# A change to a kernel

A Trainium2 kernel in raw Bass for eight cores. Each change is traced through the code before it is run; then its result is given, and at the end why.

## The inputs

From the reference program:

~~~python
D_MODEL = 1024
BATCH = 8
SEQ = 2048
DEPTH = 1
DEC_BATCH = 128
DEC_SEQ = 1
PAST_LEN = 16384
PAGE_SIZE = 128
D_A = D_MODEL
G_A = 8
D_B = D_MODEL
G_B = 8
DG_B = D_B // G_B
CHUNK = 128
CONV_W = 3
D_FF = 2816
P_DIM = 256
N_IN = 3 * D_A + 2 * D_B + 2 * D_MODEL
EPS = 1e-6
kernel_name = "hybrid_shortconv_gmlp_convffn_step"
def setup_inputs(seed: int = 0) -> dict:
    key = jax.random.key(seed)
    ks = jax.random.split(key, 24)
    f32 = jnp.float32
    def nrm(k, shape, scale):
        return jax.random.normal(k, shape, f32) * scale
    def gain(k, shape):
        return 1.0 + 0.05 * jax.random.normal(k, shape, f32)
    return {
        "x_prompt": nrm(ks[0], (BATCH, SEQ, D_MODEL), 1.0),
        "x_sample": nrm(ks[1], (DEC_BATCH, DEC_SEQ, D_MODEL), 1.0),
        "p_prompt": nrm(ks[2], (DEPTH, BATCH, SEQ, P_DIM), 1.0),
        "p_sample": nrm(ks[3], (DEPTH, DEC_BATCH, DEC_SEQ, P_DIM), 1.0),
        "state_conv_a": nrm(ks[4], (DEPTH, DEC_BATCH, CONV_W - 1, D_A), 1.0),
        "state_conv_ffn": nrm(ks[5], (DEPTH, DEC_BATCH, CONV_W - 1, 2 * D_FF), 1.0),
        "g_mix": gain(ks[6], (DEPTH, D_MODEL)),
        "w_in": nrm(ks[7], (DEPTH, D_MODEL, N_IN), D_MODEL ** -0.5),
        "w_conv_a": nrm(ks[8], (DEPTH, CONV_W, D_A), CONV_W ** -0.5),
        "w_out_a": nrm(ks[9], (DEPTH, D_A, D_MODEL), D_A ** -0.5),
        "g_v": gain(ks[10], (DEPTH, D_B)),
        "w_spatial": nrm(ks[11], (DEPTH, G_B, CHUNK, CHUNK), CHUNK ** -0.5),
        "b_spatial": 1.0 + 0.05 * jax.random.normal(ks[12], (DEPTH, G_B, CHUNK), f32),
        "w_out_b": nrm(ks[13], (DEPTH, D_B, D_MODEL), D_B ** -0.5),
        "w_o": nrm(ks[14], (DEPTH, D_MODEL, D_MODEL), 0.5 * D_MODEL ** -0.5),
        "g_ffn": gain(ks[15], (DEPTH, D_MODEL)),
        "w_up": nrm(ks[16], (DEPTH, D_MODEL, 2 * D_FF), D_MODEL ** -0.5),
        "w_conv_ffn": nrm(ks[17], (DEPTH, CONV_W, 2 * D_FF), CONV_W ** -0.5),
        "w_down": nrm(ks[18], (DEPTH, D_FF, D_MODEL), 0.5 * D_FF ** -0.5),
        "g_ple": gain(ks[19], (DEPTH, D_MODEL)),
        "w_ple_gate": nrm(ks[20], (DEPTH, D_MODEL, D_MODEL), D_MODEL ** -0.5),
        "w_ple": nrm(ks[21], (DEPTH, P_DIM, D_MODEL), P_DIM ** -0.5),
        "g_final": gain(ks[22], (D_MODEL,)),
    }
~~~

## The kernel

This version passes the check below. Parts that the changes do not touch are left out, as marked.

~~~python
import contextlib
import itertools
import numpy as np
import concourse.bass as bass
import concourse.mybir as mybir
from concourse.bass_utils import run_bass_kernel_spmd
F32 = mybir.dt.float32
BF16 = mybir.dt.bfloat16
AF = mybir.ActivationFunctionType
ALU = mybir.AluOpType
D = 1024
SEQ = 2048
NS = 16
# ... lines 14 to 16 left out
EPS = 1e-6
NCORES = 8
TT = 1040
# ... lines 20 to 44 left out
ITEMS = slab_items()
ITEM_W = {"w256": 256, "w512": 512, "ple": 1024}
ITEM_OFF = list(itertools.accumulate([128 * nk * ITEM_W[kind] for kind, _, _, nk, _ in ITEMS], initial=0))
NWPK = ITEM_OFF[-1]
class Sig:
    def __init__(self, book, name, step):
        self.sem, self.book, self.name, self.step, self.n = book.es.enter_context(book.nc.semaphore(name)), book, name, step, 0
    def up(self, *key):
        self.n += self.step
        self.book.counted[(self.name,) + key] = self.n
        return self.step
    def at(self, *key):
        return self.book.count((self.name,) + key)
# ... lines 58 to 60 left out
    def sig(self, name):
        return Sig(self, name, 1)
    def dma(self, name):
        return Sig(self, name, 16)
# ... lines 65 to 68 left out
        self.n, self.i, self.held, self.now, self.of, self.before = n, 0, set(), {}, {}, {}
    def fixed(self, name, s, n=1):
        self.of[name] = s
        self.before[name] = [self.now.get(b) for b in range(s, s + n)]
        for b in range(s, s + n):
            self.now[b] = name
    def half(self, name, s, k):
        self.of[name] = s
        self.before.setdefault(name, [None, None])[k] = self.now.get(s + k)
        self.now[s + k] = name
    def turn(self, name, n=1, hold=False):
        s = self.i % self.n
        while s + n > self.n or any(b in self.held for b in range(s, s + n)):
            s = (s + 1) % self.n
        self.i = (s + n) % self.n
        if hold:
            self.held.add(s)
        self.fixed(name, s, n)
    def let(self, name):
        self.held.discard(self.of[name])
# ... lines 89 to 95 left out
def up_order(p, cp):
# ... lines 97 to 103 left out
        return [(0, "a", 0), (0, "a", 1), (0, "b", 0), (0, "b", 1), "E0", "S0", (1, "a", 0), (1, "a", 1), (1, "b", 0), (1, "b", 1), "E1", "S1"]
# ... lines 105 to 112 stand in the diff
        for j in range(8):
# ... lines 114 to 136 left out
        if p == 1:
# ... lines 138 to 144 stand in the diff
            s.turn(("tg", p, t))
            if p == 1 and t == 3:
# ... lines 147 to 165 stand in the diff
        for t in range(8):
            s.turn(("n1", p, t), hold=True)
# ... lines 168 to 182 left out
            s.turn(("ss", 2))
# ... lines 184 to 200 stand in the diff
            s.turn(("yl", 0))
            s.turn(("yl", 1))
# ... lines 203 to 226 stand in the diff
            for what in "xcb":
# ... lines 228 to 260 left out
        for half in range(2):
# ... lines 262 to 270 left out
        for t in range(8):
            s.fixed(("g", p, t), 2 * (q % 3), 2)
            s.fixed(("e", p, t), 2 * ((q + 1) % 3), 2)
# ... lines 274 to 281 stand in the diff
                s.fixed(("n", 3), 7)
        if p == 0:
            v(1, 0, 8)
# ... lines 285 to 292 stand in the diff
def plan_ring():
    place, now, ptr = [], {}, 0
    for i, (kind, _, _, _, _) in enumerate(ITEMS + ITEMS):
# ... lines 296 to 308 left out
WIDES, ROWS, BANKS, PLACE, STAT = plan_wides(), plan_rows(), plan_banks(), plan_ring(), plan_stats()
class Items:
    def __init__(self):
# ... lines 312 to 317 left out
        self.up = [[next(n) for _ in range(2)] for _ in range(11)]
        self.dn = [[next(n) for _ in range(3)] for _ in range(2)]
        self.g = [next(n) for _ in range(2)]
# ... lines 321 to 329 stand in the diff
def build(known):
    nc = bass.Bass("TRN2", target_bir_lowering=False)
    def din(name, shape):
# ... lines 333 to 339 stand in the diff
    g_v = din("g_v", [D]); g_ffn = din("g_ffn", [D]); g_ple = din("g_ple", [D]); g_final = din("g_final", [D])
    wpk_d = din("wpk", [NWPK])
# ... lines 342 to 347 left out
    with es:
        def sb(name, shape, dt):
            return es.enter_context(nc.sbuf_tensor("s_" + name, list(shape), dt))
        h = sb("h", [128, 8, D], F32)
        hs = sb("hs", [128, 8, NS], F32)
        xn = sb("xn", [128, 8, TT], BF16)
# ... lines 354 to 357 left out
        us = R1[:, 9216 + 8 * TT:9216 + 16 * TT].rearrange("p (k t) -> p k t", k=8)
# ... lines 359 to 361 left out
        xst = [R1f[:, top - D:top]] + [R1f[:, 4608 + (t - 1) * D:4608 + t * D] for t in range(1, 8)]
# ... lines 363 to 366 left out
        idb = sb("idb", [128, 128], BF16)
        ones = sb("ones", [128, 128], BF16)
# ... lines 369 to 378 left out
        sfT = sb("sfT", [128, NS, 2, 44], F32)
        sacca = sb("sacca", [128, 8, NS], F32)
# ... lines 381 to 386 stand in the diff
        xnbs = [sb(f"xnb{i}", [128, 1024], BF16) for i in range(6)]
# ... lines 388 to 391 left out
        sig, dma = book.sig, book.dma
# ... lines 393 to 411 stand in the diff
        st_ca, st_cas, st_cf, st_cfs, st_ys = dma("st_ca"), dma("st_cas"), dma("st_cf"), dma("st_cfs"), dma("st_ys")
        st_yl = [dma("st_yl0"), dma("st_yl1")]
        def gcols(gi):
            return cols1[:, gi * 8:gi * 8 + 8]
# ... lines 416 to 419 left out
        def wide(*name):
            return wides[WIDES.of[name]]
        def row(*name):
            return xnbs[ROWS.of[name]]
        def bank(name, k=0):
            s = BANKS.of[name] + k
            return PS[:, s * 512:(s + 1) * 512]
# ... lines 427 to 429 left out
        def ss(name, rows=128):
            return st_ss[0:rows, STAT[name]:STAT[name] + 1]
        def rr(name, rows=128):
            return st_r[0:rows, STAT[name]:STAT[name] + 1]
        def item(p, i):
            kind, _, _, nk, _ = ITEMS[i]
            s, n, _ = PLACE[p * NIT + i]
            flat = ring[:, s:s + n, :].rearrange("p a b -> p (a b)")[:, 0:nk * ITEM_W[kind]]
            return flat.rearrange("p (k n) -> p k n", k=nk), flat
        def landed(p, i):
            s = l_w[PLACE[p * NIT + i][0]]
            return s.sem, s.at(p, i)
        def item_done(p, i):
# ... lines 443 to 460 left out
                    return (pe_ds, (half, q)) if p and q < 2 else (pe_dn, (p, half, 7, q))
# ... lines 462 to 469 stand in the diff
                return [(d_ab, a + (len(blocks_of(a[0])) - 1,))]
# ... lines 471 to 491 left out
        def row_done(name):
            kind, a = name[0], name[1:]
            if kind in ("v", "y", "yl"):
# ... lines 495 to 504 stand in the diff
        def bank_done(name):
# ... lines 506 to 513 stand in the diff
            if kind == "u":
# ... lines 515 to 542 left out
        def freed(plan, done, name, k=None):
            former = plan.before[name] if k is None else plan.before[name][k:k + 1]
            out = {}
            for use in former:
                for s, key in done(use) if use is not None else []:
                    out[s.name] = (s.sem, max(s.at(*key), out.get(s.name, (None, 0))[1]))
            return list(out.values())
        def pe_program(e):
            def group(out, pairs, start=True, stop=True):
                n = len(pairs)
                for k, (lhsT, rhs) in enumerate(pairs):
                    ins = e.matmul(out, lhsT=lhsT, rhs=rhs, start=start and k == 0, stop=stop and k == n - 1)
                return ins
            def turn_tile(name, src):
                pzb = bank(name).bitcast(BF16)
                for sem, n in freed(BANKS, bank_done, name):
                    e.wait_ge(sem, n)
                for k in range(8):
                    ins = e.transpose(out=pzb[:, k * 128:(k + 1) * 128], in_=src[:, k * 128:(k + 1) * 128], identity=idb[:, :])
                ins.then_inc(pe_tp.sem, pe_tp.up(*name))
            def value(p, half, t):
                wv, _ = item(p, IT.v[half])
                rows = NS if t == 8 else 128
# ... lines 566 to 572 stand in the diff
                e.wait_ge(a_ss.sem, a_ss.at(which))
                for sem, n in freed(BANKS, bank_done, ("n", which)):
# ... lines 575 to 592 stand in the diff
                blocks = blocks_of(p)
                nb = len(blocks)
                for jp in range(4):
                    for u in range(2):
                        j = 2 * jp + u
                        for w, what in enumerate("xcb"):
                            wv, _ = item(p, IT.mix[jp][w])
# ... lines 600 to 605 stand in the diff
                for jp in range(4):
                    wu, _ = item(p, IT.u[jp])
                    e.wait_ge(*landed(p, IT.u[jp]))
# ... lines 609 to 676 left out
                            turn_tile(("tp1", p, t), row("n1", p, t))
# ... lines 678 to 685 left out
                            for sem, v in freed(BANKS, bank_done, ("us", c)):
# ... lines 687 to 702 left out
                                        e.wait_ge(d_ev.sem, d_ev.at("tp1", p, t))
                            for sem, v in freed(BANKS, bank_done, ("up", p, c, ab_), q):
# ... lines 705 to 746 left out
                for t in range(8):
# ... lines 748 to 750 left out
                    for op, half in ((0, 0), (1, 0), (0, 1), (1, 1)) if last else ((0, 0), (0, 1), (1, 0), (1, 1)):
# ... lines 752 to 757 left out
                        else:
                            if t == 0 and half == 0:
                                e.wait_ge(*landed(p, IT.ple))
                                e.wait_ge(l_p.sem, l_p.at(p))
                            for sem, v in freed(BANKS, bank_done, ("e", p, t), half):
# ... lines 763 to 771 stand in the diff
                        for sem, v in freed(BANKS, bank_done, ("is",)):
                            e.wait_ge(sem, v)
                        pz = bank(("is",))
# ... lines 775 to 777 left out
                        ins.then_inc(pe_is.sem, pe_is.up())
                    if p == 1 and t == 4:
                        sample_sums(3)
                if p == 0:
# ... lines 782 to 796 stand in the diff
        def act_program(e):
            def square(src, junk, name, rows=128):
                e.activation(out=junk, in_=src, func=AF.Square, scale=1.0 / 32.0, accum_out=ss(name, rows)).then_inc(a_sq.sem, a_sq.up(*name))
            def norm_square(name, src):
                for sem, v in freed(ROWS, row_done, name):
                    e.wait_ge(sem, v)
                square(src, row(*name)[:, :], name)
            def sample_square(which):
                for sem, v in freed(ROWS, row_done, ("ss", which)):
                    e.wait_ge(sem, v)
                sq3 = row("ss", which)[:, 0:8 * NS].rearrange("p (k s) -> p k s", k=8)
# ... lines 808 to 816 stand in the diff
                    e.wait_ge(a_v.sem, a_v.at(p, 1, t))
                    square(vn3[0:rows, t, :], row("v", p, t)[0:rows, :], ("v", p, t), rows)
# ... lines 819 to 827 stand in the diff
            for p in range(2):
# ... lines 829 to 877 left out
                            e.copy(out=dst, in_=bank(("us", c))[:, 0:2 * NS].rearrange("p (a s) -> p a s", a=2)).then_inc(a_us.sem, a_us.up(c))
# ... lines 879 to 896 left out
                for half in range(2):
                    for grp in range(2):
                        for q in range(3):
                            if q == 2 and half == 1:
                                for t in range(grp * 4, grp * 4 + 4):
                                    e.wait_ge(d_hd.sem, d_hd.at(p, 1, t))
                                    norm_square(("n2", p, t), h[:, t, :])
# ... lines 904 to 909 stand in the diff
                def out_square(t):
                    for sem, v in freed(ROWS, row_done, ("y", p, t)):
# ... lines 912 to 914 left out
# ... lines 915 to 926 stand in the diff
# ... lines 927 to 941 left out
                    e.wait_ge(pe_g.sem, pe_g.at(p, t, 1))
# ... lines 943 to 952 stand in the diff
                        e.wait_ge(pe_is.sem, pe_is.at())
                        e.activation(out=wide("st")[:, 0:128], in_=bank(("is",))[:, 0:128], func=AF.Tanh, scale=0.5).then_inc(a_ist.sem, a_ist.up())
# ... lines 955 to 966 stand in the diff
                        value(1, 1, t)
        def dve_program(e):
            def turned(name, gi, tile):
                e.wait_ge(pe_tp.sem, pe_tp.at(*name))
                e.tensor_tensor(out=xn[:, :, tile * 128:(tile + 1) * 128], in0=bank(name).bitcast(BF16).rearrange("p (k t) -> p k t", k=8),
                                in1=bc_last(gcols(gi), 128), op=ALU.mult).then_inc(d_ev.sem, d_ev.up(*name))
            def norm_row(name, src, gains=None):
                e.wait_ge(g_r.sem, g_r.at(*name))
                out = row(*name)[:, :]
                if gains is None:
                    e.tensor_scalar_mul(out=out, in0=src, scalar1=rr(name)).then_inc(d_row.sem, d_row.up(*name))
                else:
                    e.scalar_tensor_tensor(out=out, in0=src, scalar=rr(name), in1=gbc[:, :], op0=ALU.mult, op1=ALU.mult).then_inc(
                        d_row.sem, d_row.up(*name))
# ... lines 981 to 996 left out
            def sample_norm(which, gi, out=None):
# ... lines 998 to 1001 left out
                e.tensor_tensor(out=t3, in0=hs[:, :, :], in1=bc_mid(rsS[:, 1, :], 8), op=ALU.mult).then_inc(d_fin.sem, d_fin.up(which, 0))
                e.wait_ge(d_fin.sem, d_fin.at(which, 0))
                e.tensor_tensor(out=t3 if out is None else out, in0=t3, in1=bc_last(gcols(gi), NS), op=ALU.mult).then_inc(
# ... lines 1005 to 1022 stand in the diff
                for j in range(8):
                    tx, cx = wide("tx", p, j), wide("cx", p, j)
                    for sem, v in freed(WIDES, wide_done, ("cx", p, j)):
# ... lines 1026 to 1089 left out
                for i in range(8):
                    for bi, (c0, n) in enumerate(blocks):
                        ta = wide("ta", p, i, bi)
                        for w, (gate, what) in enumerate((("ga", "ya"), ("gb", "yb"))):
                            th = ta[:, w * 512:w * 512 + n]
                            e.wait_ge(a_tanh.sem, a_tanh.at(p, i, bi, gate))
                            e.wait_ge(pe_gate.sem, pe_gate.at(p, i, bi, what))
                            e.scalar_tensor_tensor(out=th, in0=th, scalar=1.0, in1=bank(("gate", p, i, bi, what))[:, 0:n],
# ... lines 1098 to 1105 stand in the diff
                        e.wait_ge(l_gain.sem, l_gain.at("ffn", p))
# ... lines 1107 to 1187 left out
                def out_scale(t):
                    tg = wide("tg", p, t)
                    e.wait_ge(g_r.sem, g_r.at("y", p, t))
                    if p == 0 and t == 0:
# ... lines 1192 to 1197 stand in the diff
                        for half in range(2):
                            hc = slice(half * 512, (half + 1) * 512)
                            e.wait_ge(a_it.sem, a_it.at(p, t, half))
# ... lines 1201 to 1224 left out
                    elif p == 1 and t == 6:
# ... lines 1226 to 1233 stand in the diff
                        tg = wide("st")[:, 0:128]
                        e.wait_ge(a_ist.sem, a_ist.at())
                        e.scalar_tensor_tensor(out=tg, in0=tg, scalar=1.0, in1=bank(("is",))[:, 128:256], op0=ALU.add, op1=ALU.mult).then_inc(
# ... lines 1237 to 1241 left out
                    if p == 1 and t == 5:
# ... lines 1243 to 1252 stand in the diff
            gone = set()
            def load_items():
# ... lines 1255 to 1270 left out
            def power(name, eps, rows=128):
                e.wait_ge(a_sq.sem, a_sq.at(*name))
                e.tensor_tensor(out=ss(name, rows), in0=ss(name, rows), in1=epsc[0:rows, eps:eps + 1], op=ALU.add).then_inc(g_eps.sem, g_eps.up(*name))
                e.wait_ge(g_eps.sem, g_eps.at(*name))
                e.tensor_tensor(out=rr(name, rows), in0=ss(name, rows), in1=mhalf[0:rows, 0:1], op=ALU.pow).then_inc(g_r.sem, g_r.up(*name))
            def sample_power(which):
                e.wait_ge(d_rs.sem, d_rs.at(which))
                e.tensor_tensor(out=rsS[:, 1, :], in0=rsS[:, 0, :], in1=mhalf[:, :], op=ALU.pow).then_inc(g_rs.sem, g_rs.up(which))
# ... lines 1279 to 1293 stand in the diff
                power(("v", 0, t), 0)
            release(0, *IT.v)
            for p in range(2):
# ... lines 1297 to 1353 left out
                for half in range(2):
                    for grp in range(2):
                        for q in range(3):
# ... lines 1357 to 1359 left out
                            if p == 0 and half == 0 and (grp, q) == (1, 0):
# ... lines 1361 to 1366 stand in the diff
                        release(p, *IT.g, IT.ple)
# ... lines 1368 to 1383 left out
                    if p == 0 or t < 4:
                        e.wait_ge(d_im.sem, d_im.at(p, t, 1))
                        e.tensor_tensor(out=tg[:, 0:D], in0=tg[:, 0:D], in1=h[:, t, :], op=ALU.add).then_inc(g_ia.sem, g_ia.up(p, t))
                    if p == 0 and t > 0:
                        power(("y", p, t - 1), 1)
# ... lines 1389 to 1400 stand in the diff
                    load_items()
# ... lines 1402 to 1404 left out
        def sp_program(e):
# ... lines 1406 to 1414 stand in the diff
                e.wait_ge(d_row.sem, d_row.at(*name))
                e.dma_start_transpose(out=xn[:, :, tile * 128:(tile + 1) * 128], in_=row(*name)[:, :]).then_inc(l_tr[tile].sem, l_tr[tile].up(*name))
# ... lines 1417 to 1438 stand in the diff
            for sem, v in freed(WIDES, wide_done, ("tri",)):
                e.wait_ge(sem, v)
            e.dma_start(out=wide("tri")[:, 0:128], in_=tri_d[:, :]).then_inc(l_tri.sem, l_tri.up())
            e.dma_start(out=bbcw[:, :], in_=b_spatial.rearrange("j t -> (j t)").partition_broadcast(128)).then_inc(l_bb.sem, l_bb.up())
            e.dma_start(out=saT[:].rearrange("p s r j -> p (s r j)"), in_=sa_d[:, :]).then_inc(l_sa.sem, l_sa.up())
# ... lines 1444 to 1449 stand in the diff
                    put(("ob", 8), cvs_d[:, :], wide("ob", 8)[0:NS, 0:D])
# ... lines 1451 to 1462 left out
                if p == 1:
                    e.wait_ge(a_carry.sem, a_carry.at(p, 43))
# ... lines 1465 to 1479 stand in the diff
                if p == 0:
# ... lines 1481 to 1509 left out
    _, known = build(None)
    nc, _ = build(known)
# ... lines 1512 to 1518 left out
def make_in_maps(x_prompt, x_sample, p_prompt, p_sample, state_conv_a, state_conv_ffn,
# ... lines 1520 to 1535 left out
    for c in range(NCORES):
# ... lines 1537 to 1542 stand in the diff
        d["sa"] = f(by(state_conv_a[0, sl])); d["sf"] = f(by(state_conv_ffn[0, sl]))
# ... lines 1544 to 1566 left out
~~~

## The check

Each version is built for the chip and then run in the instruction-level simulator with its race detector on. The run must end, and the outputs must be finite and agree with the reference within bounds. A version can fail by a data race, a semaphore race, a deadlock, NaN or inf, wrong values, a read of memory that it has not written, or a refusal by the build. The simulator fills memory that was never written with NaN and refuses most reads of bytes that still belong to an earlier tile.

## Change 1, to the kernel above

~~~diff
--- before.py
+++ after.py
@@ -105,8 +105,6 @@
     return [(0, "a", 0), (0, "a", 1), (0, "b", 0), (0, "b", 1), "E0", (1, "a", 0), (1, "a", 1), (1, "b", 0), (1, "b", 1), "E1"]
 def plan_wides():
     s = Slots(8)
-    for t in range(8):
-        s.turn(("hj", t))
     s.turn(("ws",), hold=True)
     s.turn(("tri",), hold=True)
     for p in range(2):
@@ -138,7 +136,10 @@
             s.turn(("sc", 0))
             s.turn(("sc", 1))
         else:
+            for t in range(8):
+                s.turn(("xr", t))
             s.turn(("sn", 0))
+            s.turn(("rb",), hold=True)
         for t in range(8):
             if p == 1 and t == 1:
                 s.turn(("sn", 2))
@@ -147,19 +148,13 @@
                 s.turn(("st",))
             if p == 1 and t == 4:
                 s.turn(("sn", 3))
+        if p == 0:
+            s.let(("rb",))
     return s
 def plan_rows():
     s = Slots(6)
-    s.turn(("n0", 0), hold=True)
-    s.turn(("n0", 1), hold=True)
-    s.let(("n0", 0))
-    s.let(("n0", 1))
-    s.turn(("n0", 2), hold=True)
-    for t in range(8):
-        if t + 3 < 8:
-            s.turn(("n0", t + 3), hold=True)
-        if t + 2 < 8:
-            s.let(("n0", t + 2))
+    for k in range(8):
+        s.turn(("q0", k))
     for t in range(8):
         s.turn(("v", 0, t))
     for p in range(2):
@@ -184,17 +179,10 @@
         for t in range(8):
             if t > 0:
                 s.turn(("y", p, t - 1))
-            if p == 0 and t > 0:
-                s.turn(("nx", t - 1), hold=True)
-            if p == 0 and t > 2:
-                s.let(("nx", t - 3))
             if p == 1 and t == 3:
                 s.turn(("ss", 3))
         if p == 0:
-            s.turn(("nx", 7), hold=True)
             s.turn(("y", 0, 7))
-            for t in (5, 6, 7):
-                s.let(("nx", t))
             for t in v_tiles(1, 1):
                 s.turn(("v", 1, t))
         else:
@@ -203,24 +191,20 @@
     return s
 def plan_banks():
     s = Slots(8)
-    n_tp = 0
     n_v = 0
-    def tp(name):
-        nonlocal n_tp
-        n_tp += 1
-        s.fixed(name, 6 + n_tp % 2)
     def v(p, half, t):
         nonlocal n_v
         s.fixed(("v", p, half, t), n_v % 6)
         n_v += 1
-    tp(("tp0", 0))
-    tp(("tp0", 1))
-    for t in range(8):
-        v(0, 0, t)
-        if t + 2 < 8:
-            tp(("tp0", t + 2))
-    for t in range(8):
-        v(0, 1, t)
+    for t in range(6):
+        s.fixed(("v", 0, 0, t), t)
+    s.fixed(("st",), 6)
+    s.fixed(("v", 0, 0, 6), 7)
+    s.fixed(("v", 0, 0, 7), 0)
+    s.fixed(("bc", 0), 6)
+    s.fixed(("bc", 1), 1)
+    for t, b in enumerate((2, 3, 4, 5, 7, 0, 2, 3)):
+        s.fixed(("v", 0, 1, t), b)
     for p in range(2):
         nb = len(blocks_of(p))
         for j in range(8):
@@ -274,8 +258,6 @@
             q += 2
             if p == 1 and t == 1:
                 s.fixed(("n", 2), 7)
-            if p == 0 and t > 2:
-                tp(("tpx", t - 3))
             if p == 1 and t == 3:
                 s.fixed(("is",), 7)
             if p == 1 and t == 4:
@@ -285,8 +267,6 @@
             v(1, 0, 0)
             for t in range(1, 8):
                 v(1, 0, t)
-                if t in (1, 3, 4):
-                    tp(("tpx", {1: 5, 3: 6, 4: 7}[t]))
             for t in v_tiles(1, 1):
                 v(1, 1, t)
     return s
@@ -321,9 +301,13 @@
         self.ple = next(n)
 IT = Items()
 NIT = len(ITEMS)
+NEXT_STATS = {(0, 1, 0): (0, 1), (0, 1, 1): (2, 3), (0, 1, 2): (4, 5), (1, 0, 0): (6, 7)}
 def bc_mid(ap, reps):
     p = [list(x) for x in ap.ap]
     return bass.AP(ap.tensor, ap.offset, [p[0], [0, reps], p[1]])
+def bc_col(ap):
+    p = [list(x) for x in ap.ap]
+    return bass.AP(ap.tensor, ap.offset, [p[0], [0, 128]])
 def bc_last(ap, reps):
     p = [list(x) for x in ap.ap]
     return bass.AP(ap.tensor, ap.offset, [p[0], p[1], [0, reps]])
@@ -333,7 +317,8 @@
         return nc.dram_tensor(name, list(shape), F32, kind="ExternalInput").ap()
     def dout(name, shape):
         return nc.dram_tensor(name, list(shape), F32, kind="ExternalOutput").ap()
-    x_d = din("x", [SEQ, D])
+    x_d = din("x", [SEQ, D]); xt_d = din("xt", [2, 128, 8, 1024])
+    scr_d = nc.dram_tensor("scr", [1024], F32, kind="Internal").ap()
     xs_d = din("xs", [128, 8 * NS]); p_d = din("p", [128, 2, SEQ]); ps_d = din("ps", [128, 2, NS])
     sa_d = din("sa", [128, NS * 2 * 8]); sf_d = din("sf", [128, NS * 2 * 44])
     cst_d = din("cst", [128, NCST]); tri_d = din("tri", [128, 128])
@@ -381,6 +366,7 @@
         saccf = sb("saccf", [128, 44, NS], F32)
         st_ss = sb("st_ss", [128, 96], F32)
         st_r = sb("st_r", [128, 96], F32)
+        hilo = sb("hilo", [128, 2, 8], BF16)
         mhalf = sb("mhalf", [128, NS], F32)
         epsc = sb("epsc", [128, 2], F32)
         rsS = sb("rsS", [128, 2, NS], F32)
@@ -393,19 +379,24 @@
         pe_tp, pe_v, pe_mix, pe_u, pe_sp, pe_sd = sig("pe_tp"), sig("pe_v"), sig("pe_mix"), sig("pe_u"), sig("pe_sp"), sig("pe_sd")
         pe_gate, pe_o, pe_os, pe_n, pe_up, pe_us = sig("pe_gate"), sig("pe_o"), sig("pe_os"), sig("pe_n"), sig("pe_up"), sig("pe_us")
         pe_dn, pe_ds, pe_g, pe_e, pe_is = sig("pe_dn"), sig("pe_ds"), sig("pe_g"), sig("pe_e"), sig("pe_is")
+        pe_st, pe_bc = sig("pe_st"), sig("pe_bc")
         a_sq, a_v, a_x, a_tap0, a_u, a_tanh = sig("a_sq"), sig("a_v"), sig("a_x"), sig("a_tap0"), sig("a_u"), sig("a_tanh")
         a_tap2, a_carry, a_gelu, a_us, a_ss, a_gs = sig("a_tap2"), sig("a_carry"), sig("a_gelu"), sig("a_us"), sig("a_ss"), sig("a_gs")
-        a_it, a_ist, a_nx = sig("a_it"), sig("a_ist"), sig("a_nx")
+        a_it, a_ist, a_q = sig("a_it"), sig("a_ist"), sig("a_q")
         d_id, d_row, d_ev, d_cx, d_tap, d_taps, d_ab = sig("d_id"), sig("d_row"), sig("d_ev"), sig("d_cx"), sig("d_tap"), sig("d_taps"), sig("d_ab")
         d_vn, d_vo, d_ws, d_ts, d_us, d_uss, d_sacc = sig("d_vn"), sig("d_vo"), sig("d_ws"), sig("d_ts"), sig("d_us"), sig("d_uss"), sig("d_sacc")
         d_y, d_ho, d_hs, d_rs, d_fin, d_corr, d_conv = sig("d_y"), sig("d_ho"), sig("d_hs"), sig("d_rs"), sig("d_fin"), sig("d_corr"), sig("d_conv")
         d_sc, d_as, d_hd, d_im, d_ia, d_out, d_ist = sig("d_sc"), sig("d_as"), sig("d_hd"), sig("d_im"), sig("d_ia"), sig("d_out"), sig("d_ist")
+        d_xg, d_hl, d_xn = sig("d_xg"), sig("d_hl"), sig("d_xn")
         g_set, g_eps, g_r, g_cm, g_ca, g_sa, g_m = sig("g_set"), sig("g_eps"), sig("g_r"), sig("g_cm"), sig("g_ca"), sig("g_sa"), sig("g_m")
         g_act, g_ia, g_rs, g_s0 = sig("g_act"), sig("g_ia"), sig("g_rs"), sig("g_s0")
         l_cst, l_gain, l_ws, l_tri, l_bb = dma("l_cst"), dma("l_gain"), dma("l_ws"), dma("l_tri"), dma("l_bb")
         l_sa, l_sf, l_xs, l_gf, l_p, l_ps = dma("l_sa"), dma("l_sf"), dma("l_xs"), dma("l_gf"), dma("l_p"), dma("l_ps")
         l_h = [dma(f"l_h{t}") for t in range(8)]
         l_xst = [dma(f"l_xst{t}") for t in range(8)]
+        l_xr = [dma(f"l_xr{t}") for t in range(8)]
+        l_v = [dma(f"l_v{i}") for i in range(6)]
+        l_scr, l_rb = dma("l_scr"), dma("l_rb")
         l_tr = [dma(f"l_tr{t}") for t in range(8)]
         l_w = [dma(f"l_w{s}") for s in range(8)]
         st_w = [dma(f"st_w{b}") for b in range(8)]
@@ -462,8 +453,10 @@
             return pe_e, (p, 7, 1)
         def wide_done(name):
             kind, a = name[0], name[1:]
-            if kind == "hj":
-                return [(a_sq, ("n0",) + a)]
+            if kind == "xr":
+                return [(a_sq, ("nx",) + a)]
+            if kind == "rb":
+                return [(d_xn, (1, 1))]
             if kind in ("ws", "tri"):
                 return [(d_ws, ())]
             if kind == "tx":
@@ -495,10 +488,8 @@
                 return [(a_sq, name)]
             if kind == "ss":
                 return [(pe_n, a)]
-            if kind == "n0":
-                return [(pe_tp, ("tp0",) + a)]
-            if kind == "nx":
-                return [(pe_tp, ("tpx",) + a)]
+            if kind == "q0":
+                return [(pe_st, a)]
             if kind == "n1" and a[1] >= 6:
                 return [(pe_tp, ("tp1",) + a)]
             return [(l_tr[a[1]], name)]
@@ -506,8 +497,12 @@
             kind, a = name[0], name[1:]
             if kind == "v":
                 return [(a_v, a)]
-            if kind in ("tp0", "tp1", "tpx"):
+            if kind == "tp1":
                 return [(d_ev, name)]
+            if kind == "st":
+                return [(d_rs, ("x",))]
+            if kind == "bc":
+                return [(d_xn, (0,) + a)]
             if kind == "mix":
                 p, j, what, bi = a
                 return [{"x": (a_x, (p, j, bi)), "c": (d_cx, (p, j, bi)), "b": (d_ab, (p, j, bi))}[what]]
@@ -566,7 +561,12 @@
                 for sem, n in freed(BANKS, bank_done, ("v", p, half, t)):
                     e.wait_ge(sem, n)
                 pz = bank(("v", p, half, t))
-                group(pz[0:rows, :], [(xn[:, k, t * 128:t * 128 + rows], wv[:, k, :]) for k in range(8)]).then_inc(pe_v.sem, pe_v.up(p, half, t))
+                src = xn if p else us
+                for k in range(8):
+                    if p == 0 and half == 1 and t == 0 and k % 4 == 0:
+                        e.wait_ge(l_v[4 + k // 4].sem, l_v[4 + k // 4].at())
+                    ins = e.matmul(pz[0:rows, :], lhsT=src[:, k, t * 128:t * 128 + rows], rhs=wv[:, k, :], start=k == 0, stop=k == 7)
+                ins.then_inc(pe_v.sem, pe_v.up(p, half, t))
             def proj(out, wv, u, src, c0, n):
                 return group(out[:, 0:n], [(wv[:, k, u * 128:(u + 1) * 128], src[:, k, c0:c0 + n]) for k in range(8)])
             def sample_sums(which):
@@ -575,18 +575,33 @@
                     e.wait_ge(sem, n)
                 sq3 = row("ss", which)[:, 0:8 * NS].rearrange("p (k s) -> p k s", k=8)
                 group(bank(("n", which))[:, 0:NS], [(ones[:], sq3[:, k, :]) for k in range(8)]).then_inc(pe_n.sem, pe_n.up(which))
+            wv, _ = item(0, IT.v[0])
+            e.wait_ge(g_set.sem, g_set.at("ones"))
+            for k in range(8):
+                if k % 2 == 0:
+                    e.wait_ge(l_v[k // 2].sem, l_v[k // 2].at())
+                e.wait_ge(d_xg.sem, d_xg.at(k))
+                for t in range(6):
+                    ins = e.matmul(bank(("v", 0, 0, t)), lhsT=us[:, k, t * 128:(t + 1) * 128], rhs=wv[:, k, :], start=k == 0, stop=k == 7)
+                    if k == 7:
+                        ins.then_inc(pe_v.sem, pe_v.up(0, 0, t))
+                e.wait_ge(a_q.sem, a_q.at(k))
+                for t in range(8):
+                    ins = e.matmul(bank(("st",))[:, t:t + 1], lhsT=row("q0", k)[:, t * 128:(t + 1) * 128], rhs=ones[:, 0:1],
+                                   start=k == 0 and t == 0, stop=k == 7 and t == 7)
+                ins.then_inc(pe_st.sem, pe_st.up(k))
+            value(0, 0, 6)
+            value(0, 0, 7)
             e.wait_ge(d_id.sem, d_id.at())
-            for t in range(2):
-                e.wait_ge(d_row.sem, d_row.at("n0", t))
-                turn_tile(("tp0", t), row("n0", t))
-            e.wait_ge(*landed(0, IT.v[0]))
-            for t in range(8):
-                e.wait_ge(d_ev.sem, d_ev.at("tp0", t))
-                value(0, 0, t)
-                if t + 2 < 8:
-                    e.wait_ge(d_row.sem, d_row.at("n0", t + 2))
-                    turn_tile(("tp0", t + 2), row("n0", t + 2))
-            e.wait_ge(*landed(0, IT.v[1]))
+            e.wait_ge(d_hl.sem, d_hl.at(1))
+            for hf in range(2):
+                for sem, n in freed(BANKS, bank_done, ("bc", hf)):
+                    e.wait_ge(sem, n)
+                for t in range(4 * hf, 4 * hf + 4):
+                    for w in range(2):
+                        ins = e.matmul(bank(("bc", hf))[:, (t % 4) * 128:(t % 4 + 1) * 128], lhsT=bc_col(hilo[:, w, t:t + 1]), rhs=idb[:, :],
+                                       start=w == 0, stop=w == 1)
+                ins.then_inc(pe_bc.sem, pe_bc.up(hf))
             for t in range(8):
                 value(0, 1, t)
             for p in range(2):
@@ -600,6 +615,8 @@
                             if u == 0:
                                 e.wait_ge(*landed(p, IT.mix[jp][w]))
                             for bi, (c0, n) in enumerate(blocks):
+                                if p == 0 and j == 0 and what == "x":
+                                    e.wait_ge(d_xn.sem, d_xn.at(0, bi))
                                 for sem, v in freed(BANKS, bank_done, ("mix", p, j, what, bi)):
                                     e.wait_ge(sem, v)
                                 proj(bank(("mix", p, j, what, bi)), wv, u, xn, c0, n).then_inc(pe_mix.sem, pe_mix.up(p, j, what, bi))
@@ -763,9 +780,6 @@
                                 e.wait_ge(sem, v)
                             group(bank(("e", p, t), half), [(pT[:, k, tr], wpl[:, k, half * 512:(half + 1) * 512]) for k in range(2)]).then_inc(
                                 pe_e.sem, pe_e.up(p, t, half))
-                    if p == 0 and t > 2:
-                        e.wait_ge(a_nx.sem, a_nx.at(t - 3))
-                        turn_tile(("tpx", t - 3), row("nx", t - 3))
                     if p == 1 and t == 3:
                         e.wait_ge(d_fin.sem, d_fin.at(2, 1))
                         e.wait_ge(l_ps.sem, l_ps.at())
@@ -782,15 +796,10 @@
                     e.wait_ge(*landed(1, IT.v[0]))
                     e.wait_ge(d_fin.sem, d_fin.at(0, 1))
                     value(1, 0, 8)
-                    e.wait_ge(d_ev.sem, d_ev.at("tpx", 0))
-                    value(1, 0, 0)
-                    for t in range(1, 8):
-                        e.wait_ge(d_ev.sem, d_ev.at("tpx", t))
+                    for t in range(8):
+                        if t % 4 == 0:
+                            e.wait_ge(d_xn.sem, d_xn.at(1, t // 4))
                         value(1, 0, t)
-                        if t in (1, 3, 4):
-                            t2 = {1: 5, 3: 6, 4: 7}[t]
-                            e.wait_ge(a_nx.sem, a_nx.at(t2))
-                            turn_tile(("tpx", t2), row("nx", t2))
                     e.wait_ge(*landed(1, IT.v[1]))
                     for t in v_tiles(1, 1):
                         value(1, 1, t)
@@ -808,9 +817,11 @@
                 e.activation(out=sq3, in_=hs[:, :, :], func=AF.Square).then_inc(a_ss.sem, a_ss.up(which))
             def value(p, half, t):
                 rows = NS if t == 8 else 128
+                if p == 0 and half == 0:
+                    e.wait_ge(g_r.sem, g_r.at("n0", min(t // 2, 1)))
                 e.wait_ge(pe_v.sem, pe_v.at(p, half, t))
                 e.activation(out=vn3[0:rows, t, half * 512:(half + 1) * 512], in_=bank(("v", p, half, t))[0:rows, :],
-                             func=AF.Gelu_apprx_tanh).then_inc(a_v.sem, a_v.up(p, half, t))
+                             func=AF.Gelu_apprx_tanh, scale=1.0 if p else rr(("n0", t))).then_inc(a_v.sem, a_v.up(p, half, t))
                 if half == 1:
                     for sem, v in freed(ROWS, row_done, ("v", p, t)):
                         e.wait_ge(sem, v)
@@ -819,9 +830,11 @@
             e.dma_start(out=cst[:, :], in_=cst_d[:, :]).then_inc(l_cst.sem, l_cst.up())
             e.wait_ge(g_set.sem, g_set.at("mhalf"))
             e.activation(out=st_r[:, 95:96], in_=mhalf[:, 0:1], func=AF.Gelu_apprx_tanh)
-            for t in range(8):
-                e.wait_ge(l_h[t].sem, l_h[t].at(0))
-                square(h[:, t, :], wide("hj", t)[:, 0:512].bitcast(BF16), ("n0", t))
+            for k in range(8):
+                e.wait_ge(l_xst[k].sem, l_xst[k].at(0))
+                for sem, v in freed(ROWS, row_done, ("q0", k)):
+                    e.wait_ge(sem, v)
+                e.activation(out=row("q0", k)[:, :], in_=h[:, k, :], func=AF.Square).then_inc(a_q.sem, a_q.up(k))
             for half in range(2):
                 for t in range(8):
                     value(0, half, t)
@@ -904,6 +917,10 @@
                             if p == 0 and half == 0 and (grp, q) == (0, 2):
                                 e.wait_ge(l_xs.sem, l_xs.at())
                                 sample_square(0)
+                            if p == 0:
+                                for t in NEXT_STATS.get((half, grp, q), ()):
+                                    e.wait_ge(l_xr[t].sem, l_xr[t].at())
+                                    square(wide("xr", t)[:, 0:D], wide("xr", t)[:, 0:D], ("nx", t))
                 if p == 1:
                     e.wait_ge(d_hs.sem, d_hs.at(1))
                     sample_square(2)
@@ -915,12 +932,6 @@
                     else:
                         e.wait_ge(g_ia.sem, g_ia.at(p, t))
                     square(wide("tg", p, t)[:, 0:D], row("y", p, t)[:, :], ("y", p, t))
-                def next_square(t):
-                    e.wait_ge(l_xst[t].sem, l_xst[t].at())
-                    norm_square(("nx", t), xst[t])
-                def next_scale(t):
-                    e.wait_ge(g_r.sem, g_r.at("nx", t))
-                    e.activation(out=row("nx", t)[:, :], in_=xst[t], func=AF.Identity, scale=rr(("nx", t))).then_inc(a_nx.sem, a_nx.up(t))
                 for t in range(8):
                     tg = wide("tg", p, t)
                     for sem, v in freed(WIDES, wide_done, ("tg", p, t)):
@@ -943,10 +954,6 @@
                     e.activation(out=tg[:, 0:D], in_=bank2(("g", p, t)), func=AF.Tanh, scale=0.5).then_inc(a_it.sem, a_it.up(p, t, 1))
                     if t > 0:
                         out_square(t - 1)
-                    if p == 0 and t > 0:
-                        next_square(t - 1)
-                    if p == 0 and t > 1:
-                        next_scale(t - 2)
                     if p == 1 and t == 3:
                         for sem, v in freed(WIDES, wide_done, ("st",)):
                             e.wait_ge(sem, v)
@@ -955,12 +962,9 @@
                         e.wait_ge(d_ist.sem, d_ist.at(1))
                         sample_square(3)
                 if p == 0:
-                    next_square(7)
-                    next_scale(6)
                     value(1, 0, 8)
                     value(1, 0, 0)
                     out_square(7)
-                    next_scale(7)
                     for t in range(1, 8):
                         value(1, 0, t)
                     for t in v_tiles(1, 1):
@@ -1005,18 +1009,22 @@
                     d_fin.sem, d_fin.up(which, 1))
             e.wait_ge(l_cst.sem, l_cst.at())
             e.tensor_copy(out=idb[:], in_=idf).then_inc(d_id.sem, d_id.up())
-            norm_row(("n0", 0), h[:, 0, :])
-            norm_row(("n0", 1), h[:, 1, :])
-            turned(("tp0", 0), 0, 0)
-            turned(("tp0", 1), 0, 1)
-            norm_row(("n0", 2), h[:, 2, :])
-            for t in range(8):
-                if t + 3 < 8:
-                    for sem, v in freed(ROWS, row_done, ("n0", t + 3)):
-                        e.wait_ge(sem, v)
-                    norm_row(("n0", t + 3), h[:, t + 3, :])
-                if t + 2 < 8:
-                    turned(("tp0", t + 2), 0, t + 2)
+            for k in range(8):
+                e.wait_ge(l_xst[k].sem, l_xst[k].at(0))
+                e.tensor_scalar_mul(out=us[:, k, 0:1024], in0=h[:, k, :], scalar1=gcols(0)[:, k:k + 1]).then_inc(d_xg.sem, d_xg.up(k))
+            n0 = STAT[("n0", 0)]
+            e.wait_ge(pe_st.sem, pe_st.at(7))
+            e.tensor_scalar_add(out=st_ss[:, n0:n0 + 8], in0=bank(("st",))[:, 0:8], scalar1=EPS).then_inc(d_rs.sem, d_rs.up("x"))
+            e.wait_ge(g_r.sem, g_r.at("n0", 1))
+            e.tensor_copy(out=hilo[:, 0, :], in_=st_r[:, n0:n0 + 8]).then_inc(d_hl.sem, d_hl.up(0))
+            e.wait_ge(d_hl.sem, d_hl.at(0))
+            e.tensor_tensor(out=hilo[:, 1, :], in0=st_r[:, n0:n0 + 8], in1=hilo[:, 0, :], op=ALU.subtract).then_inc(d_hl.sem, d_hl.up(1))
+            for hf in range(2):
+                e.wait_ge(pe_bc.sem, pe_bc.at(hf))
+                for k in range(8):
+                    ins = e.scalar_tensor_tensor(out=xn[:, k, hf * 512:(hf + 1) * 512], in0=h[:, k, hf * 512:(hf + 1) * 512], scalar=gcols(0)[:, k:k + 1],
+                                                 in1=bank(("bc", hf)), op0=ALU.mult, op1=ALU.mult)
+                ins.then_inc(d_xn.sem, d_xn.up(0, hf))
             for p in range(2):
                 blocks = blocks_of(p)
                 nb = len(blocks)
@@ -1098,8 +1106,7 @@
                                                    op0=ALU.add, op1=ALU.mult).then_inc(d_y.sem, d_y.up(p, i, bi, what))
                 for t in range(8):
                     e.wait_ge(pe_o.sem, pe_o.at(p, t))
-                    if p == 1:
-                        e.wait_ge(l_h[t].sem, l_h[t].at(1))
+                    e.wait_ge(l_h[t].sem, l_h[t].at(p))
                     e.scalar_tensor_tensor(out=h[:, t, :], in0=h[:, t, :], scalar=2.0, in1=bank2(("o", p, t)), op0=ALU.mult, op1=ALU.add).then_inc(
                         d_ho.sem, d_ho.up(p, t))
                     if t == 1:
@@ -1192,6 +1199,16 @@
                         e.wait_ge(l_gf.sem, l_gf.at())
                     e.scalar_tensor_tensor(out=tg[:, 0:D], in0=tg[:, 0:D], scalar=rr(("y", p, t)), in1=gfbc[:, :], op0=ALU.mult, op1=ALU.mult).then_inc(
                         d_out.sem, d_out.up(p, t))
+                def next_norm(hf, ks):
+                    c = slice(hf * 512, (hf + 1) * 512)
+                    e.wait_ge(pe_g.sem, pe_g.at(0, 4 * hf + 3, 1))
+                    e.wait_ge(l_rb.sem, l_rb.at())
+                    for k in ks:
+                        e.wait_ge(l_xst[k].sem, l_xst[k].at(1))
+                        ins = e.scalar_tensor_tensor(out=xn[:, k, c], in0=xst[k][:, c], scalar=gcols(0)[:, k:k + 1], in1=wide("rb")[:, c],
+                                                     op0=ALU.mult, op1=ALU.mult)
+                        if k == 7:
+                            ins.then_inc(d_xn.sem, d_xn.up(1, hf))
                 for t in range(8):
                     tg = wide("tg", p, t)
                     if p == 1 and t == 7:
@@ -1226,8 +1243,8 @@
                         out_scale(5)
                     elif t >= 2:
                         out_scale(t - 2)
-                    if p == 0 and t > 2:
-                        turned(("tpx", t - 3), 0, t - 3)
+                    if p == 0 and t >= 4:
+                        next_norm(0, (2 * t - 8, 2 * t - 7))
                     if p == 1 and t == 1:
                         sample_norm(2, 2, xn[:, :, 1024:1040])
                     if p == 1 and t == 3:
@@ -1243,10 +1260,8 @@
                         sample_norm(3, 3)
                 if p == 0:
                     out_scale(6)
-                    turned(("tpx", 5), 0, 5)
-                    turned(("tpx", 6), 0, 6)
+                    next_norm(1, range(8))
                     out_scale(7)
-                    turned(("tpx", 7), 0, 7)
         def pool_program(e):
             issued = [0]
             limit = [1]
@@ -1279,15 +1294,25 @@
             e.memset(mhalf[:], -0.5).then_inc(g_set.sem, g_set.up("mhalf"))
             e.memset(epsc[:, 0:1], EPS)
             e.memset(epsc[:, 1:2], 4.0 * EPS)
-            load_items()
-            e.memset(ones[:], 1.0 / 1024.0)
+            def load_value(half, parts):
+                i = IT.v[half]
+                _, flat = item(0, i)
+                src = wpk_d[ITEM_OFF[i]:ITEM_OFF[i] + 128 * 4096].rearrange("(p l) -> p l", p=128)
+                n = 4096 // len(parts)
+                for q, s in enumerate(parts):
+                    e.dma_start(out=flat[:, q * n:(q + 1) * n], in_=src[:, q * n:(q + 1) * n]).then_inc(s.sem, s.up())
+            e.memset(ones[:], 1.0 / 1024.0).then_inc(g_set.sem, g_set.up("ones"))
+            load_value(0, l_v[0:4])
             e.memset(carry_a[:], 0.0).then_inc(g_set.sem, g_set.up("all"))
             e.wait_ge(g_set.sem, g_set.at("all"))
-            for t in range(8):
-                power(("n0", t), 0)
-                if t == 5:
-                    limit[0] = 2
-                    load_items()
+            e.wait_ge(l_xst[5].sem, l_xst[5].at(0))
+            load_value(1, l_v[4:6])
+            issued[0] = 2
+            n0 = STAT[("n0", 0)]
+            e.wait_ge(d_rs.sem, d_rs.at("x"))
+            for q, (lo, hi) in enumerate(((0, 2), (2, 8))):
+                e.tensor_tensor(out=st_r[:, n0 + lo:n0 + hi], in0=st_ss[:, n0 + lo:n0 + hi], in1=mhalf[:, lo:hi], op=ALU.pow).then_inc(
+                    g_r.sem, g_r.up("n0", q))
             limit[0] = 2 * NIT
             load_items()
             for t in range(8):
@@ -1361,6 +1386,9 @@
                                 sample_power(0)
                             if grp == 1:
                                 release(p, IT.dn[half][q])
+                            if p == 0:
+                                for t in NEXT_STATS.get((half, grp, q), ()):
+                                    power(("nx", t), 0)
                 for t in range(8):
                     tg = wide("tg", p, t)
                     if t == 7:
@@ -1389,12 +1417,9 @@
                     if p == 0 and t == 1:
                         limit[0] = NIT + 2
                         load_items()
-                    if p == 0 and t > 0:
-                        power(("nx", t - 1), 0)
                     if p == 1 and t == 4:
                         sample_power(3)
                 if p == 0:
-                    power(("nx", 7), 0)
                     power(("y", 0, 7), 1)
                     limit[0] = 2 * NIT
                     e.wait_ge(pe_v.sem, pe_v.at(1, 0, 6))
@@ -1406,9 +1431,8 @@
             def load_h(p, t):
                 r0 = p * 1024 + t * 128
                 e.dma_start(out=h[:, t, :], in_=x_d[r0:r0 + 128, :]).then_inc(l_h[t].sem, l_h[t].up(p))
-            def load_xst(t):
-                r0 = 1024 + t * 128
-                e.dma_start(out=xst[t], in_=x_d[r0:r0 + 128, :]).then_inc(l_xst[t].sem, l_xst[t].up())
+            def load_xt(p, k):
+                e.dma_start(out=xst[k] if p else h[:, k, :], in_=xt_d[p, :, k, :]).then_inc(l_xst[k].sem, l_xst[k].up(p))
             def gain(src, *key):
                 e.dma_start(out=gbc[:], in_=src.partition_broadcast(128)).then_inc(l_gain.sem, l_gain.up(*key))
             def turn(name, tile):
@@ -1417,22 +1441,11 @@
             def put(name, dst, src):
                 s = st_w[WIDES.of[name]]
                 e.dma_start(out=dst, in_=src).then_inc(s.sem, s.up(*name))
-            load_h(0, 0)
-            load_h(0, 1)
-            e.wait_ge(l_h[0].sem, l_h[0].at(0))
-            load_h(0, 2)
-            e.wait_ge(*landed(0, IT.v[0]))
-            load_h(0, 3)
-            e.wait_ge(l_h[1].sem, l_h[1].at(0))
-            load_h(0, 4)
-            e.wait_ge(l_h[2].sem, l_h[2].at(0))
-            load_h(0, 5)
-            e.wait_ge(l_h[3].sem, l_h[3].at(0))
-            load_h(0, 6)
-            e.wait_ge(l_h[4].sem, l_h[4].at(0))
-            load_h(0, 7)
+            for k in range(8):
+                load_xt(0, k)
             e.wait_ge(a_v.sem, a_v.at(0, 0, 7))
             gain(g_v, "v", 0)
+            e.wait_ge(d_xn.sem, d_xn.at(0, 1))
             for sem, v in freed(WIDES, wide_done, ("ws",)):
                 e.wait_ge(sem, v)
             e.dma_start(out=wide("ws")[:, 0:1024], in_=w_spatial[:, :]).then_inc(l_ws.sem, l_ws.up())
@@ -1444,6 +1457,8 @@
             e.dma_start(out=sfT[:].rearrange("p s r c -> p (s r c)"), in_=sf_d[:, :]).then_inc(l_sf.sem, l_sf.up())
             e.dma_start(out=hs[:].rearrange("p k s -> p (k s)"), in_=xs_d[:, :]).then_inc(l_xs.sem, l_xs.up())
             e.dma_start(out=gfbc[:], in_=g_final.partition_broadcast(128)).then_inc(l_gf.sem, l_gf.up())
+            for t in range(8):
+                load_h(0, t)
             for p in range(2):
                 if p == 1:
                     e.wait_ge(d_vo.sem, d_vo.at(8))
@@ -1465,15 +1480,27 @@
                     e.dma_start(out=cf_d[:, :], in_=carry_f[:].rearrange("p r c -> p (r c)")).then_inc(st_cf.sem, st_cf.up())
                     e.wait_ge(a_us.sem, a_us.at(21))
                     e.dma_start(out=cfs_d[:, :], in_=sfT[:].rearrange("p s r c -> p (s r c)")).then_inc(st_cfs.sem, st_cfs.up())
+                if p == 0:
+                    for t in range(8):
+                        for sem, v in freed(WIDES, wide_done, ("xr", t)):
+                            e.wait_ge(sem, v)
+                        e.dma_start(out=wide("xr", t)[:, 0:D], in_=x_d[1024 + t * 128:1024 + (t + 1) * 128, :]).then_inc(l_xr[t].sem, l_xr[t].up())
+                    nx = STAT[("nx", 0)]
+                    e.wait_ge(g_r.sem, g_r.at("nx", 7))
+                    e.dma_start(out=scr_d[:].rearrange("(t p) -> p t", p=128), in_=st_r[:, nx:nx + 8], allow_slow_non_contiguous=True).then_inc(l_scr.sem, l_scr.up())
+                    for sem, v in freed(WIDES, wide_done, ("rb",)):
+                        e.wait_ge(sem, v)
+                    e.wait_ge(l_scr.sem, l_scr.at())
+                    e.dma_start(out=wide("rb")[:, 0:1024], in_=scr_d.partition_broadcast(128)).then_inc(l_rb.sem, l_rb.up())
                 for t in range(8):
                     if t == 6 and p == 0:
                         e.wait_ge(pe_dn.sem, pe_dn.at(0, 1, 7, 2))
-                        load_xst(0)
-                        load_xst(1)
+                        load_xt(1, 0)
+                        load_xt(1, 1)
                     turn(("n2", p, t), t)
                 if p == 0:
-                    for t in range(2, 8):
-                        load_xst(t)
+                    for k in range(2, 8):
+                        load_xt(1, k)
                 def put_y(t):
                     e.wait_ge(d_out.sem, d_out.at(p, t))
                     put(("tg", p, t), y_d[p * 1024 + t * 128:p * 1024 + (t + 1) * 128, :], wide("tg", p, t)[:, 0:D])
@@ -1537,6 +1564,7 @@
         sl = slice(c * NS, (c + 1) * NS)
         d = dict(shared)
         d["x"] = f(x_prompt[c])
+        d["xt"] = f(np.asarray(x_prompt[c]).reshape(2, 1024, 8, 128).transpose(0, 3, 2, 1))
         d["xs"] = f(np.asarray(x_sample[sl, 0]).reshape(NS, 8, 128).transpose(2, 1, 0).reshape(128, 8 * NS))
         d["p"] = f(np.asarray(p_prompt[0, c]).reshape(SEQ, 2, 128).transpose(2, 1, 0))
         d["ps"] = f(np.asarray(p_sample[0, sl, 0]).reshape(NS, 2, 128).transpose(2, 1, 0))
~~~

### Trace

1. The diff, hunk by hunk.
- `plan_wides`: `hj` goes; eight `xr` turns and a held `rb` arrive in p=0, let at its end.
- `plan_rows`: `n0` and `nx` become eight `q0` turns over 6 rows.
- `plan_banks`: `tp()` goes; v on banks 0-5, `st` on 6, v6 on 7, v7 on 0, `bc` on 6 and 1, second half on 2,3,4,5,7,0,2,3. `tpx` goes.
- Helpers: `NEXT_STATS`, `bc_col`; DRAM `xt`, `scr`; SBUF `hilo`; about 21 more semaphores.
- `wide_done`, `row_done`, `bank_done`: entries for the new names.
- PE: reads `us` for p=0 values, adds sums of squares and a broadcast matmul, drops the transposes.
- ACT: squares to `q0`, Gelu with `scale=rr(("n0", t))`, squares of `xr`.
- DVE: `us`, `hilo`, `xn` from `bc`, `next_norm`.
- Pool: `load_value`, vector pow, `nx` powers.
- SP: `load_xt`, `xr`, `scr`, `rb`, later `load_h`. Host: `xt`.

2. Input layout. `reshape(2, 1024, 8, 128).transpose(0, 3, 2, 1)` gives (half, feature, k, token), which is `[2, 128, 8, 1024]`. `h[:, k, :]` then holds features k*128+p over tokens, and `gcols(0)[:, k:k + 1]` is the matching gain. Each `load_xt(0, k)` raises `l_xst[k]` to 16; DVE and ACT both wait on it.

3. Weights. `load_value(0, l_v[0:4])` splits 4096 columns into 1024, two k of 512 each; PE waits `l_v[k // 2]` at k=0,2,4,6. The second uses 2048, four k, with waits at k=0 and 4. Each semaphore carries one DMA, so 16 means landed. `issued[0] = 2` replaces the two loads that limits 1 and 2 gave.

4. Can the sums of squares lose their accumulation? Six v groups are open in banks 0-5 and `st` is alone in 6. Only k=0, t=0 has start. The Trainium skill's PSUM page says a first matmul clears the written bits of the whole bank over the quadrants it writes; M is 128, so columns 1-7 at k=0 overwrite, and k=1..7 add. Operands: a `q0` slice [128,128] and `ones[:, 0:1]` holding 1/1024, guarded by `g_set.at("ones")`. The result is the mean square per token.

5. Rows. q0 0-5 take rows 0-5; q0 6 reuses row 0 and waits `pe_st` for key 0, which PE raises after its k=0 pass. PE at k=6 needs `a_q.at(6)`, which needs `pe_st` 1: no cycle. The `v` rows start at row 2, and the first six wait on `pe_st` for keys 2 and later.

6. Startup cycle? DVE adds EPS after `pe_st.at(7)` and raises `d_rs` for "x". Pool waits for that and raises `g_r` for columns 0-1 and then 2-7; `mhalf[:, 2:8]` matches in shape. ACT value(0,0,0) waits key ("n0",0), and t=2 waits ("n0",1). PE v7 on bank 0 waits for `a_v` of tile 0, available by then. Neither DVE nor Pool waits on v6 or v7 for this, so the chain runs forward. The printed code takes `STAT` for 8 consecutive columns; `plan_stats` is left out, so that stays open.

7. Broadcast. `bc_col` keeps the partition step and makes a step-0 run of 128, so lhsT[tok, m] = hilo[tok]; with `idb` as the moving operand, each output row holds the token values. Low part: `r - hi`, after `d_hl.at(0)`. Start at w=0 for each 128-column block clears bits of finished blocks but keeps their data, and w=1 adds where w=0 set them. bc 0 waits `d_rs` "x"; bc 1 in bank 1 waits `a_v` of tile 1. DVE reads one PSUM tensor and one SBUF tensor, which is legal.

8. Bank reuse in the second half: t=0..3 on 2-5 wait for first-half tiles 2-5; t=4 on 7 for tile 6; t=5 on 0 for tile 7; t=6,7 on 2,3 for (0,1,0), (0,1,1). Later users of 6 and 1 wait on `d_xn` (0,0), (0,1). Whether a left-out line still calls `tp` for `tp1` cannot be seen.

9. Does `load_h(0, t)` overwrite `h` too soon? SP waits `d_xn.at(0, 1)` before `ws`, and the loads come later on that queue. That value follows `pe_bc`, `d_hl`, `g_r`, `pe_st` 7 and `a_q` 7, so both readers are finished. DVE now waits `l_h[t].at(p)` for both p before the residual.

10. `us` is overwritten later in the u phase, in left-out lines. PE's value matmuls precede its u matmuls, and the skill's TensorE page says matmuls complete in order, so a `pe_u` wait would cover the reads.

11. `xr`. With all slots free there are eight turns, then `sn 0` on xr 0's slot, `rb` on xr 1's, and tg 0-5 on those of xr 2-7. tg 6 falls on sn 0's; tg 7 skips held `rb` and follows tg 0. So tg 7 waits for the store of tg 0, whose `out_scale(0)` runs at DVE t=2: no cycle. ACT squares in place after `l_xr[t]`, and `rb`'s load waits `a_sq` for nx 1.

12. SP now waits `g_r.at("nx", 7)` before the n2 turns. Squares 6 and 7 run at (half 1, grp 0, q 0), ahead of n2's norms at q=2, and Pool raises them in the same pass. The down projections do not need n2. `scr` is written as (t p), awaited by `l_scr`, then broadcast by token: column t*128+p matches `xst` tokens. `allow_slow_non_contiguous` is a builder option whose handling is not printed.

13. `next_norm(0, ...)` at t=4..7 covers k=0..7. It writes xn columns 0-511 after `pe_g.at(0, 3, 1)`, the last gate read of those tiles; `next_norm(1)` waits for (0,7,1). `l_xst[k].at(1)` is 32, and those loads keep the old `pe_dn` guard. PE waits `d_xn` (1,0) at t=0 and (1,1) at t=4. `next_norm(1)` comes after `out_scale(6)`, needing Pool's power of y 6 at t=7, and ACT squares y 6 inside t=7; none of these wait on value(1,0,4). `out_scale(7)` follows the `next_norm(0, ...)` that raises `d_xn` (1,0), so ACT's wait on value(1,0,0) is not circular.

14. `rb` is returned on `d_xn` (1,1). The `d_xn` counts are 1,2,3,4 in DVE order, and every increment comes from DVE. `hilo` is 32 bytes per partition. The semaphores come to about 150 of the 256 on the core, of which some are reserved.

15. Weighing. No fault follows from the printed lines. The open points are the order of `STAT`, a leftover `tp` call and the strided store option, all hidden. The riskiest new access is `next_norm` writing `xn` while PE still gates; `e.wait_ge(pe_g.sem, pe_g.at(0, 4 * hf + 3, 1))` closes it. The forecast is a pass.

Verdict before the run: it passes the check (chance of passing: 75 in 100).

### Result

The version passed the check. It also gave the right result on a Trainium2 chip.

## Why change 1 passed

A near version failed with a data race:

~~~text
RaceCondition: Single-core race (core 0)
READ(s_ones) without proper synchronization with prior op WRITE(s_ones) which is Pool instruction #12, but this READ is only synchronized with Pool instructions through #5.
Prior Instruction I-10588 :  PL Memset out=[dt.bfloat16@s_ones_set:[[128, 128], [1, 128]]] mode=Const constant=14976  update:S[g_set]++1
Current Instruction I-55 :  PE Matmult out=[dt.float32@pq_set+3072:[[4096, 128], [1, 1]]] in=[dt.bfloat16@s_ones_set:[[128, 128], [1, 1]], dt.bfloat16@s_xnb0_set:[[1024, 128], [1, 128]]] start_tensor_calc=True stop_tensor_calc=False tile_size=(128, 128) tile_position=(0, 0) 
~~~

From that version to this one:

~~~diff
--- before.py
+++ after.py
@@ -577,4 +577,5 @@
                 group(bank(("n", which))[:, 0:NS], [(ones[:], sq3[:, k, :]) for k in range(8)]).then_inc(pe_n.sem, pe_n.up(which))
             wv, _ = item(0, IT.v[0])
+            e.wait_ge(g_set.sem, g_set.at("ones"))
             for k in range(8):
                 if k % 2 == 0:
@@ -1301,6 +1302,6 @@
                 for q, s in enumerate(parts):
                     e.dma_start(out=flat[:, q * n:(q + 1) * n], in_=src[:, q * n:(q + 1) * n]).then_inc(s.sem, s.up())
+            e.memset(ones[:], 1.0 / 1024.0).then_inc(g_set.sem, g_set.up("ones"))
             load_value(0, l_v[0:4])
-            e.memset(ones[:], 1.0 / 1024.0).then_inc(g_set.sem, g_set.up("ones"))
             e.memset(carry_a[:], 0.0).then_inc(g_set.sem, g_set.up("all"))
             e.wait_ge(g_set.sem, g_set.at("all"))
~~~

The place most easily broken is the new early read of `ones`: at k=0 the `st` matmul on PE takes `rhs=ones[:, 0:1]`, which Pool fills. `e.wait_ge(g_set.sem, g_set.at("ones"))`, ahead of the k loop, holds PE until that memset's own increment. The rule comes from the skill pages: engines run in parallel and only a semaphore orders them.

The near version already put an increment on the memset but had no PE wait. Its message names the pair: Pool instruction #12 (I-10588, the Memset that updates `g_set`) against Matmult I-55, which reads `s_ones` and `s_xnb0`, so a `q0` row. PE was ordered only through Pool #5, seven instructions before that memset. Counted back at one instruction per printed line (four DMAs, two `epsc` memsets), #5 is the `mhalf` memset, whose increment ACT awaits before it raises the `a_q` that PE waits for. The passing version adds the wait and moves the memset above `load_value(0, l_v[0:4])`, so the increment need not follow four DMA issues. Whether the move alone would pass is not run; here Pool issues the DMAs of `load_value(0, l_v[0:4])` without waiting for the memset, so their landing is no completion signal for it.

In the starting kernel the memset carried no signal, but the `g_set.up("all")` after it and Pool's wait on it preceded the `power` calls that raise `g_r`. The first PE work waited for rows scaled after `g_r`, and the printed PE read of `ones` came later, in `sample_sums`.

The trace in hindsight. Step 4 decided it: it names the new operand `ones[:, 0:1]` and the wait `g_set.at("ones")` that guards it. Step 1's "drops the transposes" is too broad: those of `tp0` and `tpx` go, while `turn_tile(("tp1", p, t), row("n1", p, t))` stays. The recounts hold: 21 more semaphores (with `a_q` in place of `a_nx`), 150 in all, 32 bytes for `hilo`.

Step 15 ranks `next_norm` as the riskiest access, while the fault shown by a run lay at the read of `ones`. Steps 6, 8, 10, 11 and 12 lean on left-out lines or on an unprinted builder option. The pass settles, for the simulator and in the chip's values, the order of `STAT`, a leftover `tp` call and the strided store to `scr`.

To carry over. When a change makes an engine read a constant earlier than before, check that something this engine waits on, directly or through other engines' waits, shows the fill complete, such as the fill's own increment; an increment that no engine waits for orders nothing.
